# A change to a kernel

A Trainium2 kernel in Tile. Each change is traced through the code before it is run; then its result is given, and at the end why.

## The reference

~~~python
import jax, jax.numpy as jnp
from jax import lax
import numpy as np
D_MODEL = 1024
BATCH = 1
SEQ = 2048
DEPTH = 1
CHUNK = 64
D_MIX = D_MODEL
HEAD_DIM = 64
N_HEADS_A = 8
N_HEADS_B = 8
D_A = N_HEADS_A * HEAD_DIM
D_B = N_HEADS_B * HEAD_DIM
SG_BLOCK = 128
Q_BLOCK = 128
D_FF = 2816
CONV_W = 3
EPS = 1e-6
D_IN = 2 * D_A + 3 * D_B + N_HEADS_B
kernel_name = "hymba_gmlp_fox_convffn"
def rms_norm(x, g):
    xf = x.astype(jnp.float32)
    y = xf * lax.rsqrt(jnp.mean(xf * xf, axis=-1, keepdims=True) + EPS)
    return (y * g.astype(jnp.float32)).astype(x.dtype)
def spatial_gating(u, v, ln_g, w_s, b_s):
    B, S, _ = u.shape
    n = S // SG_BLOCK
    v = v.reshape(B, n, SG_BLOCK, N_HEADS_A, HEAD_DIM)
    vf = v.astype(jnp.float32)
    mu = jnp.mean(vf, axis=-1, keepdims=True)
    var = jnp.mean(jnp.square(vf - mu), axis=-1, keepdims=True)
    vn = ((vf - mu) * lax.rsqrt(var + EPS) * ln_g.astype(jnp.float32)).astype(u.dtype)
    pos_chunk = jnp.arange(SG_BLOCK) // CHUNK
    mask = pos_chunk[:, None] >= pos_chunk[None, :]
    w = jnp.where(mask[None], w_s, 0).astype(u.dtype)
    mixed = jnp.einsum('hts,bnshd->bnthd', w, vn) + b_s.T.astype(u.dtype)[None, None, :, :, None]
    out = u.reshape(B, n, SG_BLOCK, N_HEADS_A, HEAD_DIM) * mixed
    return out.reshape(B, S, D_A)
def forgetting_attention(q, k, v, f_logit):
    B, S, H, Dh = q.shape
    n = S // Q_BLOCK
    scale = Dh ** -0.5
    c = jnp.cumsum(jax.nn.log_sigmoid(f_logit.astype(jnp.float32)), axis=1)
    c = c.transpose(0, 2, 1)
    qb = q.reshape(B, n, Q_BLOCK, H, Dh).transpose(1, 0, 3, 2, 4)
    cb = c.reshape(B, H, n, Q_BLOCK).transpose(2, 0, 1, 3)
    kpos = jnp.arange(S)
    def block(args):
        i, qi, ci = args
        s = jnp.einsum('bhtd,bshd->bhts', qi, k, preferred_element_type=jnp.float32) * scale
        s = s + ci[..., :, None] - c[:, :, None, :]
        qpos = i * Q_BLOCK + jnp.arange(Q_BLOCK)
        s = jnp.where(kpos[None, :] <= qpos[:, None], s, -jnp.inf)
        p = jax.nn.softmax(s, axis=-1)
        return jnp.einsum('bhts,bshd->bthd', p.astype(v.dtype), v)
    out = lax.map(block, (jnp.arange(n), qb, cb))
    return out.transpose(1, 0, 2, 3, 4).reshape(B, S, H * Dh)
def conv_ffn(h, w_up, w_conv, b_conv, w_down):
    a = h @ w_up
    C = a.shape[-1]
    a = lax.conv_general_dilated(
        a, w_conv[:, None, :].astype(a.dtype), window_strides=(1,),
        padding=[(CONV_W - 1, 0)], dimension_numbers=('NWC', 'WIO', 'NWC'),
        feature_group_count=C) + b_conv.astype(a.dtype)
    g, val = jnp.split(a, 2, axis=-1)
    return (jax.nn.silu(g) * val) @ w_down
def setup_inputs(seed: int = 0) -> dict:
    key = jax.random.key(seed)
    ks = jax.random.split(key, 14)
    L = DEPTH
    nrm = jax.random.normal
    return {
        "x": nrm(ks[0], (BATCH, SEQ, D_MODEL), jnp.float32),
        "norm_mix_g": 1.0 + 0.02 * nrm(ks[1], (L, D_MODEL), jnp.float32),
        "w_in": nrm(ks[2], (L, D_MODEL, D_IN), jnp.float32) * D_MODEL ** -0.5,
        "f_bias": 3.0 + 0.5 * nrm(ks[3], (L, N_HEADS_B), jnp.float32),
        "sg_ln_g": 1.0 + 0.02 * nrm(ks[4], (L, N_HEADS_A, HEAD_DIM), jnp.float32),
        "sg_w": nrm(ks[5], (L, N_HEADS_A, SG_BLOCK, SG_BLOCK), jnp.float32) * SG_BLOCK ** -0.5,
        "sg_b": 1.0 + 0.1 * nrm(ks[6], (L, N_HEADS_A, SG_BLOCK), jnp.float32),
        "w_out": nrm(ks[7], (L, D_MIX, D_MODEL), jnp.float32) * D_MIX ** -0.5,
        "norm_ffn_g": 1.0 + 0.02 * nrm(ks[8], (L, D_MODEL), jnp.float32),
        "w_up": nrm(ks[9], (L, D_MODEL, 2 * D_FF), jnp.float32) * D_MODEL ** -0.5,
        "w_conv": nrm(ks[10], (L, CONV_W, 2 * D_FF), jnp.float32) * CONV_W ** -0.5,
        "b_conv": 0.02 * nrm(ks[11], (L, 2 * D_FF), jnp.float32),
        "w_down": nrm(ks[12], (L, D_FF, D_MODEL), jnp.float32) * D_FF ** -0.5,
        "norm_final_g": 1.0 + 0.02 * nrm(ks[13], (D_MODEL,), jnp.float32),
    }
def reference(x, norm_mix_g, w_in, f_bias, sg_ln_g, sg_w, sg_b, w_out,
              norm_ffn_g, w_up, w_conv, b_conv, w_down, norm_final_g):
    B, S, _ = x.shape
    for l in range(DEPTH):
        h = rms_norm(x, norm_mix_g[l])
        z = h @ w_in[l]
        o = 0
        u_a = jax.nn.gelu(z[..., o:o + D_A], approximate=False); o += D_A
        v_a = jax.nn.gelu(z[..., o:o + D_A], approximate=False); o += D_A
        q_b = z[..., o:o + D_B].reshape(B, S, N_HEADS_B, HEAD_DIM); o += D_B
        k_b = z[..., o:o + D_B].reshape(B, S, N_HEADS_B, HEAD_DIM); o += D_B
        v_b = z[..., o:o + D_B].reshape(B, S, N_HEADS_B, HEAD_DIM); o += D_B
        f_logit = z[..., o:o + N_HEADS_B] + f_bias[l].astype(z.dtype)
        out_a = spatial_gating(u_a, v_a, sg_ln_g[l], sg_w[l], sg_b[l])
        out_b = forgetting_attention(q_b, k_b, v_b, f_logit)
        x = x + jnp.concatenate([out_a, out_b], axis=-1) @ w_out[l]
        x = x + conv_ffn(rms_norm(x, norm_ffn_g[l]), w_up[l], w_conv[l], b_conv[l], w_down[l])
    return rms_norm(x, norm_final_g)
_drawn_inputs = setup_inputs
def setup_inputs(seed=0):
    import zlib
    import numpy as np
    out = dict(_drawn_inputs(seed))
    spreads = {}
    factors = {'norm_mix_g': 3.347,
     'sg_ln_g': 7.966,
     'norm_ffn_g': 12.255,
     'b_conv': 24.799,
     'norm_final_g': 20.645,
     'sg_b': 2.865}
    for name, (base, spread) in spreads.items():
        noise = np.random.default_rng([zlib.crc32(name.encode()), seed]).standard_normal(out[name].shape)
        drawn = base * np.exp(spread * noise) if base else spread * noise
        out[name] = __import__('jax').numpy.asarray(drawn.astype(out[name].dtype))
    for name, factor in factors.items():
        out[name] = (out[name] * factor).astype(out[name].dtype)
    return out
~~~

## The kernel

This version passes the check below.

~~~python
from contextlib import ExitStack
import concourse.bass as bass
import concourse.tile as tile
from concourse import mybir
from concourse.masks import make_identity
from concourse._compat import with_exitstack
F32 = mybir.dt.float32
F32R = mybir.dt.float32r
BF16 = mybir.dt.bfloat16
AF = mybir.ActivationFunctionType
ALU = mybir.AluOpType
AX = mybir.AxisListType
PSUM = bass.MemoryType.PSUM
DRAM = bass.MemoryType.DRAM
P = 128
S = 2048
D = 1024
KC = D // P
DFF = 2816
NF = DFF // P
HALF = 1024
TB = 512
EPS = 1e-6
BIG = 1e30
DEPTH = {"tp": 2, "raw": 2}
def f32(ap):
    return ap.bitcast(F32)
class Block:
    def __init__(self, ctx, tc, a):
        self.ctx, self.tc, self.nc, self.a = ctx, tc, tc.nc, a
        self.uid = 0
        self.bufs = {}
        self.depth = dict(DEPTH)
    def nm(self, s):
        self.uid += 1
        return f"{s}_{self.uid}"
    def til(self, pool, shape, dt, tag, bufs=None):
        n = self.bufs.setdefault((pool, tag), bufs or self.depth.get(tag))
        kw = {} if n is None else {"bufs": n}
        return pool.tile(shape, dt, tag=tag, name=self.nm(tag), **kw)
    def bufs_for(self, **kw):
        self.depth.update(kw)
    def cast_pool(self, out, in_):
        self.nc.gpsimd.tensor_scalar(out, in_, 1.0, 0.0, ALU.mult, ALU.add)
    def load_unit(self, src, inner, eng=None):
        nc = self.nc
        raw = self.til(self.wpool, [P, 1024], F32, "raw")
        hi = self.til(self.wpool, [P, 1024], F32R, "whi")
        lo = self.til(self.wpool, [P, 1024], F32R, "wlo")
        v = lambda t: t.rearrange("p (a b) -> p a b", b=inner)
        nc.sync.dma_start(v(raw), src)
        self.cast_pool(hi, raw)
        (eng or nc.vector).tensor_tensor(lo, raw, f32(hi), op=ALU.subtract)
        return v(hi), v(lo)
    def rms_scale(self, pool, src, junk):
        nc = self.nc
        ss = self.til(pool, [P, 1], F32, "ss")
        nc.scalar.activation(junk, src, AF.Square, accum_out=ss)
        rs = self.til(pool, [P, 1], F32, "rs")
        nc.vector.tensor_scalar(rs, ss, 1.0 / D, EPS, ALU.mult, ALU.add)
        r = self.til(pool, [P, 1], F32, "rstd")
        nc.gpsimd.tensor_tensor(r, rs, self.mhalf[:, 0:1], op=ALU.pow)
        return r
    def transpose_split(self, pp, tag, rows, c, g, hi, lo):
        nc = self.nc
        ps = self.til(pp, [P, TB], F32, tag)
        for i in range(4):
            nc.tensor.transpose(ps[:, i * P:(i + 1) * P], rows[i][:, c * P:(c + 1) * P], self.ident)
        if g is None:
            nc.scalar.activation(hi, ps, AF.Copy)
            nc.vector.tensor_tensor(lo, ps, f32(hi), op=ALU.subtract)
        else:
            nc.scalar.activation(hi, ps, AF.Copy, scale=g)
            nc.vector.scalar_tensor_tensor(lo, ps, g, f32(hi), op0=ALU.mult, op1=ALU.subtract)
    def mm3(self, ps, ah, al, bh, bl, first=True, last=True):
        n = len(ah)
        mm = self.nc.tensor.matmul
        for k in range(n):
            mm(ps, lhsT=ah[k], rhs=bh[k], start=first and k == 0, stop=False)
            mm(ps, lhsT=ah[k], rhs=bl[k], start=False, stop=False)
            mm(ps, lhsT=al[k], rhs=bh[k], start=False, stop=last and k == n - 1)
    def constants(self):
        nc, a = self.nc, self.a
        cp = self.cpool = self.ctx.enter_context(self.tc.tile_pool(name="const", bufs=1))
        self.ident = cp.tile([P, P], F32, name="ident")
        make_identity(nc, self.ident)
        self.mhalf = cp.tile([P, 64], F32, name="mhalf")
        nc.gpsimd.memset(self.mhalf, -0.5)
        self.colA = cp.tile([P, 112], F32, name="colA")
        self.colB = cp.tile([P, 96], F32, name="colB")
        self.halo = cp.tile([P, 2 * NF, 2], F32, name="halo")
        nc.gpsimd.memset(self.halo, 0.0)
        with self.tc.tile_pool(name="cst", bufs=1) as st, self.tc.tile_pool(name="cps", bufs=1, space=PSUM) as pp:
            r0 = st.tile([112, P], F32, name="r0")
            r1 = st.tile([96, P], F32, name="r1")
            cv = a["w_conv"][0].rearrange("w (c p) -> w c p", p=P)
            nc.sync.dma_start(r0[0:8, :], a["norm_mix_g"][0].rearrange("(c p) -> c p", p=P))
            nc.sync.dma_start(r0[8:16, :], a["norm_ffn_g"][0].rearrange("(c p) -> c p", p=P))
            nc.sync.dma_start(r0[16:24, :], a["sg_b"][0])
            nc.sync.dma_start(r0[24:68, :], cv[0])
            nc.sync.dma_start(r0[68:112, :], cv[1])
            nc.sync.dma_start(r1[0:44, :], cv[2])
            nc.sync.dma_start(r1[44:88, :], a["b_conv"][0].rearrange("(c p) -> c p", p=P))
            nc.sync.dma_start(r1[88:96, :], a["sg_b"][0])
            p0 = pp.tile([P, 112], F32, name="p0")
            p1 = pp.tile([P, 96], F32, name="p1")
            nc.tensor.transpose(p0, r0, self.ident[:112, :112])
            nc.tensor.transpose(p1, r1, self.ident[:96, :96])
            nc.vector.tensor_copy(self.colA, p0)
            nc.vector.tensor_copy(self.colB, p1)
        self.g_mix = self.colA[:, 0:8]
        self.g_ffn = self.colA[:, 8:16]
        self.sgb = self.colA[:, 16:24]
        self.cw0 = self.colA[:, 24:68]
        self.cw1 = self.colA[:, 68:112]
        self.cw2 = self.colB[:, 0:44]
        self.cb = self.colB[:, 44:88]
    def scratch(self):
        dp = self.ctx.enter_context(self.tc.tile_pool(name="dram", bufs=1, space=DRAM))
        t = lambda n, s: [dp.tile(s, F32, name=f"{n}{i}") for i in range(2)]
        self.qh = t("qh", [8, 64, HALF])
        self.ql = t("ql", [8, 64, HALF])
        self.kh = t("kh", [8, 64, HALF])
        self.kl = t("kl", [8, 64, HALF])
        self.cn = t("cn", [8, 2, HALF])
        self.cc = t("cc", [8, 2, HALF])
        self.vd = t("vd", [HALF, 8, P])
        self.mixh = [dp.tile([D, TB], F32, name=f"mixh{i}") for i in range(4)]
        self.mixl = [dp.tile([D, TB], F32, name=f"mixl{i}") for i in range(4)]
        self.x1 = [dp.tile([TB, D], F32, name=f"x1_{i}") for i in range(4)]
    def phase_a(self):
        tc = self.tc
        with ExitStack() as es:
            self.tpool = es.enter_context(tc.tile_pool(name="hT", bufs=2))
            sp = es.enter_context(tc.tile_pool(name="apool", bufs=2))
            kp = es.enter_context(tc.tile_pool(name="aconst", bufs=1))
            pp = es.enter_context(tc.tile_pool(name="aps", bufs=1, space=PSUM))
            self.a_consts(kp, sp, pp)
            hT = [self.a_norm(0, b, sp, pp) for b in range(2)]
            for half in range(2):
                hT = self.a_half(half, hT, sp, kp, pp)
    def a_consts(self, kp, sp, pp):
        nc, a = self.nc, self.a
        w_in = a["w_in"][0].rearrange("(c p) n -> p c n", p=P)
        self.w_in = w_in
        wfr = kp.tile([P, 8, 8], F32, name="wfr")
        nc.sync.dma_start(wfr, w_in[:, :, 2560:2568])
        self.wf = kp.tile([P, 8, 16], F32R, name="wf")
        nc.vector.tensor_copy(self.wf[:, :, 0:8], wfr)
        nc.vector.tensor_tensor(self.wf[:, :, 8:16], wfr, f32(self.wf[:, :, 0:8]), op=ALU.subtract)
        self.fb = kp.tile([P, 8], F32, name="fb")
        nc.sync.dma_start(self.fb, a["f_bias"].broadcast_to([P, 8]))
        self.lng = kp.tile([P, 512], F32, name="lng")
        nc.sync.dma_start(self.lng, a["sg_ln_g"].rearrange("l h d -> l (h d)").broadcast_to([P, 512]))
        self.tri = kp.tile([P, 896], F32R, name="tri")
        tf = self.til(sp, [P, 1024], F32, "x", 4)[:, 0:896]
        nc.gpsimd.memset(tf, 1.0)
        nc.gpsimd.affine_select(out=tf, in_=tf, compare_op=ALU.is_ge, fill=0.0, base=-384,
                                pattern=[[1, 896]], channel_multiplier=-1)
        nc.vector.tensor_copy(self.tri, tf)
        self.carry = kp.tile([8, 1], F32, name="carry")
        nc.gpsimd.memset(self.carry, 0.0)
        sw = self.til(sp, [P, 1024], F32, "x", 4)
        nc.sync.dma_start(sw.rearrange("t (h s) -> t h s", h=8), a["sg_w"][0].rearrange("h t s -> t h s"))
        nc.gpsimd.memset(sw.rearrange("t (h s) -> t h s", h=8)[0:64, :, 64:128], 0.0)
        self.swh = kp.tile([P, 8, P], F32R, name="swh")
        self.swl = kp.tile([P, 8, P], F32R, name="swl")
        for q in range(2):
            ps = self.til(pp, [P, TB], F32, "tp", 2)
            for i in range(4):
                h = q * 4 + i
                nc.tensor.transpose(ps[:, i * P:(i + 1) * P], sw[:, h * P:(h + 1) * P], self.ident)
            hi = self.swh[:, 4 * q:4 * q + 4, :].rearrange("p a b -> p (a b)")
            lo = self.swl[:, 4 * q:4 * q + 4, :].rearrange("p a b -> p (a b)")
            nc.scalar.activation(hi, ps, AF.Copy)
            nc.vector.tensor_tensor(lo, ps, f32(hi), op=ALU.subtract)
    def a_norm(self, half, blk, sp, pp):
        nc = self.nc
        xs = []
        for i in range(4):
            t0 = half * HALF + blk * TB + i * P
            x = self.til(sp, [P, D], F32, "x", 4)
            nc.sync.dma_start(x, self.a["x"][0, t0:t0 + P, :])
            junk = self.til(sp, [P, D], BF16, "ln", 4)
            r = self.rms_scale(sp, x, junk)
            nc.gpsimd.tensor_scalar(x, x, r, 0.0, ALU.mult, ALU.add)
            xs.append(x)
        hi = self.til(self.tpool, [P, KC, TB], F32R, "thi", 2)
        lo = self.til(self.tpool, [P, KC, TB], F32R, "tlo", 2)
        for c in range(KC):
            self.transpose_split(pp, "tp", xs, c, self.g_mix[:, c:c + 1], hi[:, c, :], lo[:, c, :])
        return hi, lo
    def a_half(self, half, hT, sp, kp, pp):
        nc = self.nc
        ch = lambda t, sl: [t[:, k, sl] for k in range(KC)]
        for b in range(2):
            self.a_forget(half, b, hT[b], sp, pp)
        for kind, col in (("k", 1536), ("q", 1024)):
            for c in range(4):
                wh, wl = self.load_unit(self.w_in[:, :, col + c * P:col + (c + 1) * P], P)
                for b in range(2):
                    ps = self.til(pp, [P, TB], F32, "mm", 4)
                    self.mm3(ps, ch(wh, slice(0, P)), ch(wl, slice(0, P)),
                             ch(hT[b][0], slice(0, TB)), ch(hT[b][1], slice(0, TB)))
                    hi = self.til(sp, [P, TB], F32R, "st", 6)
                    lo = self.til(sp, [P, TB], F32R, "st", 6)
                    sc = -0.125 if kind == "q" else 1.0
                    nc.scalar.activation(hi, ps, AF.Copy, scale=sc)
                    nc.vector.scalar_tensor_tensor(lo, ps, sc, f32(hi), op0=ALU.mult, op1=ALU.subtract)
                    dh, dl = (self.qh, self.ql) if kind == "q" else (self.kh, self.kl)
                    tsl = slice(b * TB, (b + 1) * TB)
                    nc.sync.dma_start(dh[half][2 * c:2 * c + 2, :, tsl].rearrange("h d t -> (h d) t"), f32(hi))
                    nc.sync.dma_start(dl[half][2 * c:2 * c + 2, :, tsl].rearrange("h d t -> (h d) t"), f32(lo))
        def token_major(col):
            us = [self.load_unit(self.w_in[:, 2 * j:2 * j + 2, col:col + 512], 512) for j in range(4)]
            wh = [us[k // 2][0][:, k % 2, :] for k in range(KC)]
            wl = [us[k // 2][1][:, k % 2, :] for k in range(KC)]
            for t in range(8):
                ps = self.til(pp, [P, TB], F32, "mm", 4)
                tsl = slice((t % 4) * P, (t % 4 + 1) * P)
                self.mm3(ps, ch(hT[t // 4][0], tsl), ch(hT[t // 4][1], tsl), wh, wl)
                yield t, ps
        for t, ps in token_major(2048):
            v = self.til(sp, [P, 8, P], F32R, "vst", 1)
            pv = ps.rearrange("p (h d) -> p h d", h=8)
            nc.scalar.activation(v[:, :, 0:64], pv, AF.Copy)
            nc.vector.tensor_tensor(v[:, :, 64:128], pv, f32(v[:, :, 0:64]), op=ALU.subtract)
            nc.sync.dma_start(self.vd[half][t * P:(t + 1) * P], f32(v))
        u = self.til(kp, [P, 8, TB], F32, "u", 1)
        for t, ps in token_major(0):
            nc.scalar.activation(u[:, t, :], ps, AF.Gelu)
        vh = vl = None
        nxt = []
        for t, ps in token_major(512):
            if t % 4 == 0:
                vh = self.til(kp, [P, 4, TB], F32R, "vnh", 1)
                vl = self.til(kp, [P, 4, TB], F32R, "vnl", 1)
            self.a_layernorm(ps, vh[:, t % 4, :], vl[:, t % 4, :], sp)
            if t % 4 == 3:
                if half == 0:
                    nxt.append(self.a_norm(1, t // 4, sp, pp))
                self.a_gate(u[:, t - 3:t + 1, :], vh, vl, pp)
                self.a_mix(half * 2 + t // 4, u[:, t - 3:t + 1, :], sp, pp)
        return nxt
    def a_mix(self, blk, u, sp, pp):
        for c in range(4):
            hi = self.til(sp, [P, TB], F32R, "st", 6)
            lo = self.til(sp, [P, TB], F32R, "st", 6)
            self.transpose_split(pp, "tp", [u[:, i, :] for i in range(4)], c, None, hi, lo)
            cs = slice(c * P, (c + 1) * P)
            self.nc.sync.dma_start(self.mixh[blk][cs, :], f32(hi))
            self.nc.sync.dma_start(self.mixl[blk][cs, :], f32(lo))
    def a_gate(self, u, vh, vl, pp):
        nc = self.nc
        for h in range(8):
            ps = self.til(pp, [P, 4, 64], F32, "gt", 2)
            hs = slice(h * 64, (h + 1) * 64)
            nc.tensor.matmul(ps, lhsT=self.swh[:, h, :], rhs=vh[:, :, hs], start=True, stop=False)
            nc.tensor.matmul(ps, lhsT=self.swh[:, h, :], rhs=vl[:, :, hs], start=False, stop=False)
            nc.tensor.matmul(ps, lhsT=self.swl[:, h, :], rhs=vh[:, :, hs], start=False, stop=True)
            nc.vector.scalar_tensor_tensor(u[:, :, hs], ps, self.sgb[:, h:h + 1], u[:, :, hs],
                                           op0=ALU.add, op1=ALU.mult)
    def a_layernorm(self, ps, vh, vl, sp):
        nc = self.nc
        h3 = lambda t: t.rearrange("p (h d) -> p h d", h=8)
        v = self.til(sp, [P, TB], F32, "ln", 4)
        nc.scalar.activation(v, ps, AF.Gelu)
        st = self.til(sp, [P, 8], F32, "lns", 6)
        nc.vector.tensor_reduce(st, h3(v), axis=AX.X, op=ALU.add)
        mu = self.til(sp, [P, 8], F32, "lns", 6)
        nc.vector.tensor_scalar(mu, st, 1.0 / 64, None, ALU.mult)
        bc = lambda t: t.unsqueeze(2).broadcast_to([P, 8, 64])
        nc.vector.tensor_tensor(h3(v), h3(v), bc(mu), op=ALU.subtract)
        sq = self.til(sp, [P, TB], F32, "ln", 4)
        nc.scalar.activation(sq, v, AF.Square)
        s2 = self.til(sp, [P, 8], F32, "lns", 6)
        nc.vector.tensor_reduce(s2, h3(sq), axis=AX.X, op=ALU.add)
        nc.vector.tensor_scalar(s2, s2, 1.0 / 64, EPS, ALU.mult, ALU.add)
        r = self.til(sp, [P, 8], F32, "lns", 6)
        nc.gpsimd.tensor_tensor(r, s2, self.mhalf[:, 0:8], op=ALU.pow)
        nc.vector.tensor_tensor(h3(v), h3(v), bc(r), op=ALU.mult)
        nc.gpsimd.tensor_tensor(v, v, self.lng, op=ALU.mult)
        self.cast_pool(vh, v)
        nc.vector.tensor_tensor(vl, v, f32(vh), op=ALU.subtract)
    def a_forget(self, half, b, hT, sp, pp):
        nc = self.nc
        pl = self.til(pp, [16, TB], F32, "gt", 2)
        for k in range(KC):
            nc.tensor.matmul(pl, lhsT=self.wf[:, k, :], rhs=hT[0][:, k, :], start=k == 0, stop=False)
            nc.tensor.matmul(pl, lhsT=self.wf[:, k, :], rhs=hT[1][:, k, :], start=False, stop=k == KC - 1)
        lg = self.til(sp, [16, TB], F32, "ln", 4)
        nc.scalar.activation(lg, pl, AF.Copy)
        pt = self.til(pp, [P, 4, 16], F32, "gt", 2)
        for i in range(4):
            nc.tensor.transpose(pt[:, i, :], lg[:, i * P:(i + 1) * P], self.ident[:16, :16])
        t = lambda: self.til(sp, [P, 4, 8], F32, "fs", 12)
        z0, z = t(), t()
        nc.vector.tensor_copy(z0, pt[:, :, 8:16])
        nc.vector.tensor_tensor(z, pt[:, :, 0:8], z0, op=ALU.add)
        nc.vector.tensor_tensor(z, z, self.fb.unsqueeze(1).broadcast_to([P, 4, 8]), op=ALU.add)
        az, e, u, d, ru, lu = t(), t(), t(), t(), t(), t()
        nc.scalar.activation(az, z, AF.Abs)
        nc.scalar.activation(e, az, AF.Exp, scale=-1.0)
        nc.vector.tensor_scalar(u, e, 1.0, None, ALU.add)
        nc.vector.scalar_tensor_tensor(d, u, -1.0, e, op0=ALU.add, op1=ALU.subtract)
        nc.vector.reciprocal(ru, u)
        nc.vector.tensor_tensor(d, d, ru, op=ALU.mult)
        nc.scalar.activation(lu, u, AF.Ln)
        nc.vector.tensor_tensor(lu, lu, d, op=ALU.subtract)
        nc.vector.scalar_tensor_tensor(lu, z, 0.0, lu, op0=ALU.min, op1=ALU.subtract)
        lh = self.til(sp, [P, 4, 8], F32R, "fr", 4)
        ll = self.til(sp, [P, 4, 8], F32R, "fr", 4)
        nc.vector.tensor_copy(lh, lu)
        nc.vector.tensor_tensor(ll, lu, f32(lh), op=ALU.subtract)
        pc = self.til(pp, [8, TB], F32, "gt", 2)
        for i in range(4):
            w = self.tri[:, 384 - P * i:384 - P * i + TB]
            nc.tensor.matmul(pc, lhsT=lh[:, i, :], rhs=w, start=i == 0, stop=False)
            nc.tensor.matmul(pc, lhsT=ll[:, i, :], rhs=w, start=False, stop=i == 3)
        c = self.til(sp, [8, TB], F32, "ln", 4)
        nc.vector.tensor_scalar(c, pc, self.carry, None, ALU.add)
        nc.vector.tensor_copy(self.carry, c[:, TB - 1:TB])
        tsl = slice(b * TB, (b + 1) * TB)
        for sc, dst in ((1.0, self.cc), (-1.0, self.cn)):
            rh = self.til(sp, [8, TB], F32R, "st", 6)
            rl = self.til(sp, [8, TB], F32R, "st", 6)
            nc.scalar.activation(rh, c, AF.Copy, scale=sc)
            nc.vector.scalar_tensor_tensor(rl, c, sc, f32(rh), op0=ALU.mult, op1=ALU.subtract)
            nc.sync.dma_start(dst[half][:, 0, tsl], f32(rh))
            nc.sync.dma_start(dst[half][:, 1, tsl], f32(rl))
    def phase_bc(self):
        tc = self.tc
        with ExitStack() as es:
            cp = es.enter_context(tc.tile_pool(name="cpool", bufs=1))
            pp = es.enter_context(tc.tile_pool(name="bcps", bufs=1, space=PSUM))
            with ExitStack() as eb:
                bp = eb.enter_context(tc.tile_pool(name="bpool", bufs=1))
                kp = eb.enter_context(tc.tile_pool(name="bconst", bufs=1))
                self.b_consts(kp)
                for _ in self.b_half(0, bp, pp):
                    pass
                fill = self.c_half(0, cp, pp)
                for _ in self.b_half(1, bp, pp):
                    next(fill, None)
                for _ in fill:
                    pass
            for _ in self.c_half(1, cp, pp):
                pass
    def b_consts(self, kp):
        nc = self.nc
        self.nrow = 10
        self.bufs_for(s=3, t=2, o=1, mm=2)
        mask = self.mask = kp.tile([P, TB], F32, name="mask")
        nc.gpsimd.memset(mask, 0.0)
        nc.gpsimd.affine_select(out=mask, in_=mask, compare_op=ALU.is_ge, fill=BIG, base=384,
                                pattern=[[-1, TB]], channel_multiplier=1)
        self.M1 = [kp.tile([P, TB], F32R, name=f"m1_{j}") for j in range(6)]
        self.T1 = [kp.tile([P, TB], F32R, name=f"t1_{i}") for i in range(2)]
        self.nm1 = self.nt1 = 0
        for m in self.M1:
            nc.gpsimd.memset(f32(m[64:128, :]), 0.0)
            nc.sync.dma_start(f32(m[66:68, :]), self.ones_d)
        for t in self.T1:
            nc.gpsimd.memset(f32(t[64:128, :]), 0.0)
            nc.gpsimd.memset(f32(t[64:66, :]), 1.0)
    def b_half(self, half, bp, pp):
        nc = self.nc
        for h in range(8):
            M1, M2, V = [], [], []
            for j in range(2 * half + 2):
                hf, sl = j // 2, slice((j % 2) * TB, (j % 2 + 1) * TB)
                m1 = self.M1[self.nm1 % 6]
                self.nm1 += 1
                nc.sync.dma_start(f32(m1[0:64, :]), self.kh[hf][h, :, sl])
                nc.sync.dma_start(f32(m1[64:66, :]), self.cc[hf][h, :, sl])
                m2 = self.til(bp, [P, TB], F32R, "m2", 6)
                nc.sync.dma_start(f32(m2[0:64, :]), self.kh[hf][h, :, sl])
                nc.sync.dma_start(f32(m2[64:128, :]), self.kl[hf][h, :, sl])
                v = self.til(bp, [P, 4, P], F32R, "v", 6)
                nc.sync.dma_start(f32(v), self.vd[hf][sl, h, :].rearrange("(c p) d -> p c d", p=P))
                M1.append(m1)
                M2.append(m2)
                V.append(v)
            for tb in (2 * half, 2 * half + 1):
                self.b_piece(h, tb, self.T1[self.nt1 % 2], M1, M2, V, bp, pp)
                self.nt1 += 1
                yield
    def b_piece(self, h, tb, t1, M1, M2, V, bp, pp):
        nc = self.nc
        hf, sl = tb // 2, slice((tb % 2) * TB, (tb % 2 + 1) * TB)
        nc.sync.dma_start(f32(t1[0:64, :]), self.qh[hf][h, :, sl])
        nc.sync.dma_start(f32(t1[66:68, :]), self.cn[hf][h, :, sl])
        t2 = self.til(bp, [P, TB], F32R, "t2", 2)
        nc.sync.dma_start(f32(t2[0:64, :]), self.ql[hf][h, :, sl])
        nc.sync.dma_start(f32(t2[64:128, :]), self.qh[hf][h, :, sl])
        rows = []
        for tt in range(4):
            ts = slice(tt * P, (tt + 1) * P)
            N = tb * TB + (tt + 1) * P
            row = [self.til(bp, [P, HALF], F32, "row", self.nrow) for _ in range(0, N, HALF)]
            mn = self.til(bp, [P, 4], F32, "mn", 6)
            for sb in range(tb + 1):
                n = TB if sb < tb else (tt + 1) * P
                ps = self.til(pp, [P, TB], F32, "s")
                nc.tensor.matmul(ps[:, :n], lhsT=t1[:, ts], rhs=M1[sb][:, :n], start=True, stop=False)
                nc.tensor.matmul(ps[:, :n], lhsT=t2[:, ts], rhs=M2[sb][:, :n], start=False, stop=True)
                init = mn[:, sb - 1:sb] if sb else 3.0e38
                o = (sb % 2) * TB
                dst = row[sb // 2][:, o:o + n]
                if sb < tb:
                    nc.vector.tensor_scalar(dst, ps, 1.0, init, ALU.mult, ALU.min, accum_out=mn[:, sb:sb + 1])
                else:
                    o = 384 - tt * P
                    nc.vector.tensor_tensor_reduce(dst, ps[:, :n], self.mask[:, o:], 1.0, init,
                                                   ALU.add, ALU.min, mn[:, sb:sb + 1])
            sm = self.til(bp, [P, 4], F32, "sm", 6)
            for i, r in enumerate(row):
                n = min(HALF, N - i * HALF)
                nc.scalar.activation(r[:, :n], r[:, :n], AF.Exp, scale=-1.0, bias=mn[:, tb:tb + 1],
                                     accum_out=sm[:, i:i + 1])
            tot = sm[:, 0:1]
            if len(row) == 2:
                tot = sm[:, 2:3]
                nc.vector.tensor_tensor(tot, sm[:, 0:1], sm[:, 1:2], op=ALU.add)
            nc.vector.reciprocal(sm[:, 3:4], tot)
            for i, r in enumerate(row):
                n = min(HALF, N - i * HALF)
                nc.gpsimd.tensor_scalar(r[:, :n], r[:, :n], sm[:, 3:4], 0.0, ALU.mult, ALU.add)
            rows.append(row)
        po = self.til(pp, [P, TB], F32, "o")
        ns = 4 * tb + 4
        for sc in range(ns):
            j = max(0, sc - 4 * tb)
            pt = self.til(pp, [P, TB], F32, "t")
            for tt in range(j, 4):
                nc.tensor.transpose(pt[:, tt * P:(tt + 1) * P],
                                    rows[tt][sc // 8][:, (sc % 8) * P:(sc % 8 + 1) * P], self.ident)
            ph = self.til(bp, [P, TB], F32R, "ph", 3)
            pl = self.til(bp, [P, TB], F32R, "pl", 3)
            c = slice(j * P, TB)
            nc.scalar.activation(ph[:, c], pt[:, c], AF.Copy)
            nc.vector.tensor_tensor(pl[:, c], pt[:, c], f32(ph[:, c]), op=ALU.subtract)
            v = V[sc // 4][:, sc % 4, :]
            nc.tensor.matmul(po[:, c], lhsT=v, rhs=ph[:, c], start=sc == 0, stop=False)
            nc.tensor.matmul(po[:, c], lhsT=v, rhs=pl[:, c], start=False, stop=sc == ns - 1)
        tmp = self.til(bp, [64, TB], F32, "tmp", 1)
        nc.scalar.activation(tmp, po[64:128, :], AF.Copy)
        nc.vector.tensor_tensor(tmp, po[0:64, :], tmp, op=ALU.add)
        oh = self.til(bp, [64, TB], F32R, "oh", 1)
        ol = self.til(bp, [64, TB], F32R, "ol", 1)
        self.cast_pool(oh, tmp)
        nc.gpsimd.tensor_tensor(ol, tmp, f32(oh), op=ALU.subtract)
        cs = slice(512 + h * 64, 512 + (h + 1) * 64)
        nc.sync.dma_start(self.mixh[tb][cs, :], f32(oh))
        nc.sync.dma_start(self.mixl[tb][cs, :], f32(ol))
    def c_half(self, half, cp, pp):
        nc = self.nc
        w_out = self.a["w_out"][0].rearrange("(c p) n -> p c n", p=P)
        for blk in (2 * half, 2 * half + 1):
            mh, ml = [], []
            for k in range(0, KC, 2):
                ks = slice(k * P, (k + 2) * P)
                for lst, src, tag in ((mh, self.mixh, "mhi"), (ml, self.mixl, "mlo")):
                    m = self.til(cp, [P, 2, TB], F32R, tag, 5)
                    nc.sync.dma_start(f32(m), src[blk][ks, :].rearrange("(c p) t -> p c t", p=P))
                    lst += [m[:, 0, :], m[:, 1, :]]
            for col in range(2):
                cs = slice(col * 512, (col + 1) * 512)
                us = [self.load_unit(w_out[:, 2 * j:2 * j + 2, cs], 512, nc.gpsimd) for j in range(4)]
                wh = [us[k // 2][0][:, k % 2, :] for k in range(KC)]
                wl = [us[k // 2][1][:, k % 2, :] for k in range(KC)]
                for t in range(4):
                    ts = slice(t * P, (t + 1) * P)
                    t0 = blk * TB + t * P
                    x = self.til(cp, [P, TB], F32, "x1", 3)
                    nc.sync.dma_start(x, self.a["x"][0, t0:t0 + P, cs])
                    ps = self.til(pp, [P, TB], F32, "mm")
                    self.mm3(ps, [m[:, ts] for m in mh], [m[:, ts] for m in ml], wh, wl)
                    nc.vector.tensor_tensor(x, ps, x, op=ALU.add)
                    nc.sync.dma_start(self.x1[blk][ts, cs], x)
                    yield
    def phase_d(self):
        tc = self.tc
        with ExitStack() as es:
            self.tpool = es.enter_context(tc.tile_pool(name="hT2", bufs=2))
            self.accp = es.enter_context(tc.tile_pool(name="acc", bufs=8))
            dp = es.enter_context(tc.tile_pool(name="dpool", bufs=1))
            pp = es.enter_context(tc.tile_pool(name="dps", bufs=1, space=PSUM))
            self.gfin = self.til(dp, [P, D], F32, "gfin", 1)
            self.nc.sync.dma_start(self.gfin, self.a["norm_final_g"].unsqueeze(0).broadcast_to([P, D]))
            self.bufs_for(mm=3, dn=3, tp=2)
            hT = [self.d_norm(0, b, dp, pp) for b in range(2)]
            for half in range(2):
                hT = self.d_half(half, hT, dp, pp)
    def d_norm(self, half, b, dp, pp):
        nc = self.nc
        rows = []
        for i in range(4):
            x = self.til(dp, [P, D], F32, "h2", 4)
            nc.sync.dma_start(x, self.x1[2 * half + b][i * P:(i + 1) * P, :])
            junk = self.til(dp, [P, D], BF16, "a", 4)
            r = self.rms_scale(dp, x, junk)
            nc.gpsimd.tensor_scalar(x, x, r, 0.0, ALU.mult, ALU.add)
            rows.append(x)
        hi = self.til(self.tpool, [P, KC, TB], F32R, "thi", 2)
        lo = self.til(self.tpool, [P, KC, TB], F32R, "tlo", 2)
        for c in range(KC):
            self.transpose_split(pp, "tp", rows, c, self.g_ffn[:, c:c + 1], hi[:, c, :], lo[:, c, :])
        return hi, lo
    def d_up(self, f, wg, wv, hT, b, dp, pp):
        nc = self.nc
        outs = []
        for ch, (wh, wl) in ((f, wg), (NF + f, wv)):
            ps = self.til(pp, [P, TB], F32, "mm")
            self.mm3(ps, [wh[:, k, :] for k in range(KC)], [wl[:, k, :] for k in range(KC)],
                     [hT[b][0][:, k, :] for k in range(KC)], [hT[b][1][:, k, :] for k in range(KC)])
            t = self.til(dp, [P, TB], F32, "t", 4)
            a = self.til(dp, [P, TB + 2], F32, "a", 4)
            cc = slice(ch, ch + 1)
            nc.scalar.activation(a[:, 2:TB + 2], ps, AF.Copy)
            nc.vector.tensor_copy(a[:, 0:2], self.halo[:, ch, :])
            nc.vector.tensor_copy(self.halo[:, ch, :], a[:, TB:TB + 2])
            nc.scalar.activation(t, ps, AF.Identity, scale=self.cw2[:, cc], bias=self.cb[:, cc])
            nc.vector.scalar_tensor_tensor(t, a[:, 1:TB + 1], self.cw1[:, cc], t, op0=ALU.mult, op1=ALU.add)
            nc.vector.scalar_tensor_tensor(t, a[:, 0:TB], self.cw0[:, cc], t, op0=ALU.mult, op1=ALU.add)
            outs.append(t)
        g, v = outs
        nc.scalar.activation(g, g, AF.Silu)
        nc.vector.tensor_tensor(v, g, v, op=ALU.mult)
        hi = self.til(dp, [P, TB], F32R, "ahi", 6)
        lo = self.til(dp, [P, TB], F32R, "alo", 6)
        self.cast_pool(hi, v)
        nc.vector.tensor_tensor(lo, v, f32(hi), op=ALU.subtract)
        return hi, lo
    def d_down(self, act, dn, acc, pp):
        nc = self.nc
        G = len(act)
        for t in range(4):
            ts = slice(t * P, (t + 1) * P)
            for col in range(2):
                cs = slice(col * 512, (col + 1) * 512)
                ps = self.til(pp, [P, TB], F32, "dn")
                self.mm3(ps, [a[0][:, ts] for a in act], [a[1][:, ts] for a in act],
                         [d[0][:, 0, cs] for d in dn], [d[1][:, 0, cs] for d in dn])
                ac = acc[t][:, cs]
                nc.vector.tensor_tensor(ac, ps, ac, op=ALU.add)
    def d_half(self, half, hT, dp, pp):
        nc = self.nc
        w_up = self.a["w_up"][0].rearrange("(c p) n -> p c n", p=P)
        w_down = self.a["w_down"][0].rearrange("(f p) n -> p f n", p=P)
        acc = []
        for t in range(8):
            x = self.til(self.accp, [P, D], F32, "acc")
            nc.sync.dma_start(x, self.x1[2 * half + t // 4][(t % 4) * P:(t % 4 + 1) * P, :])
            acc.append(x)
        G = 2
        late = None
        nxt = []
        for f0 in range(0, NF, G):
            act = [[], []]
            for f in range(f0, f0 + G):
                wg = self.load_unit(w_up[:, :, f * P:(f + 1) * P], P)
                wv = self.load_unit(w_up[:, :, DFF + f * P:DFF + (f + 1) * P], P)
                for b in range(2):
                    act[b].append(self.d_up(f, wg, wv, hT, b, dp, pp))
                    if late:
                        late()
                        late = None
                    if half == 0 and f == NF - 1:
                        nxt.append(self.d_norm(1, b, dp, pp))
            dn = [self.load_unit(w_down[:, f:f + 1, :], D) for f in range(f0, f0 + G)]
            self.d_down(act[0], dn, acc[0:4], pp)
            late = lambda a=act[1], d=dn: self.d_down(a, d, acc[4:8], pp)
        late()
        for t in range(8):
            t0 = half * HALF + t * P
            o = self.til(dp, [P, D], F32, "h2", 4)
            r = self.rms_scale(dp, acc[t], o)
            nc.vector.scalar_tensor_tensor(o, acc[t], r, self.gfin, op0=ALU.mult, op1=ALU.mult)
            nc.sync.dma_start(self.out[t0:t0 + P, :], o)
        return nxt
@with_exitstack
def block_kernel(ctx, tc, ins, out):
    nc = tc.nc
    b = Block(ctx, tc, ins)
    b.out = out[0]
    b.constants()
    b.scratch()
    dp = ctx.enter_context(tc.tile_pool(name="dram1", bufs=1, space=DRAM))
    b.ones_d = dp.tile([2, TB], F32, name="ones_d")
    with tc.tile_pool(name="onesp", bufs=1) as op:
        ones = op.tile([2, TB], F32, name="ones")
        nc.gpsimd.memset(ones, 1.0)
        nc.sync.dma_start(b.ones_d, ones)
    b.wpool = ctx.enter_context(tc.tile_pool(name="wpool", bufs=5))
    b.phase_a()
    b.phase_bc()
    b.phase_d()
_INS = ["x", "norm_mix_g", "w_in", "f_bias", "sg_ln_g", "sg_w", "sg_b", "w_out",
        "norm_ffn_g", "w_up", "w_conv", "b_conv", "w_down", "norm_final_g"]
def kernel(**inputs):
    import numpy as _np
    import concourse.bacc as _bacc
    import concourse.tile as _tile
    from concourse import mybir as _mybir
    from concourse.bass_utils import run_bass_kernel_spmd as _run
    nc = _bacc.Bacc("TRN2", target_bir_lowering=False, num_devices=1)
    arrays, args = {}, {}
    for name in _INS:
        v = _np.ascontiguousarray(_np.asarray(inputs[name]))
        arrays[f"in_{name}_dram"] = v
        args[name] = nc.dram_tensor(f"in_{name}_dram", v.shape, _mybir.dt.from_np(v.dtype), kind="ExternalInput").ap()
    out = nc.dram_tensor("out_0_dram", (1, S, D), _mybir.dt.float32, kind="ExternalOutput").ap()
    with _tile.TileContext(nc) as tc:
        block_kernel(tc, args, out)
    r = _run(nc, [arrays], core_ids=[0])
    return r.results[0]["out_0_dram"]
~~~

## The check

Each version is built for the chip and then run in the instruction-level simulator with its race detector on. The run must end, and the outputs must be finite and agree with the reference within bounds. A version can fail by a data race, a semaphore race, a deadlock, NaN or inf, wrong values, a read of memory that it has not written, or a refusal by the build. The simulator fills memory that was never written with NaN and refuses most reads of bytes that still belong to an earlier tile. Tile gives a tile its slot at its first write; tiles of one tag take their slots in the order in which the code first writes them, while other ready work may be reordered; a deadlock over slots is found when the kernel is built.

## Change 1, to the kernel above

~~~diff
--- before.py
+++ after.py
@@ -118,10 +118,8 @@
     def scratch(self):
         dp = self.ctx.enter_context(self.tc.tile_pool(name="dram", bufs=1, space=DRAM))
         t = lambda n, s: [dp.tile(s, F32, name=f"{n}{i}") for i in range(2)]
-        self.qh = t("qh", [8, 64, HALF])
-        self.ql = t("ql", [8, 64, HALF])
-        self.kh = t("kh", [8, 64, HALF])
-        self.kl = t("kl", [8, 64, HALF])
+        for n in ("qh", "ql", "kh", "kl"):
+            setattr(self, n, t(n, [512, HALF]))
         self.cn = t("cn", [8, 2, HALF])
         self.cc = t("cc", [8, 2, HALF])
         self.vd = t("vd", [HALF, 8, P])
@@ -204,13 +202,12 @@
                              ch(hT[b][0], slice(0, TB)), ch(hT[b][1], slice(0, TB)))
                     hi = self.til(sp, [P, TB], F32R, "st", 6)
                     lo = self.til(sp, [P, TB], F32R, "st", 6)
-                    sc = -0.125 if kind == "q" else 1.0
+                    sc = 0.125 if kind == "q" else 1.0
                     nc.scalar.activation(hi, ps, AF.Copy, scale=sc)
                     nc.vector.scalar_tensor_tensor(lo, ps, sc, f32(hi), op0=ALU.mult, op1=ALU.subtract)
-                    dh, dl = (self.qh, self.ql) if kind == "q" else (self.kh, self.kl)
-                    tsl = slice(b * TB, (b + 1) * TB)
-                    nc.sync.dma_start(dh[half][2 * c:2 * c + 2, :, tsl].rearrange("h d t -> (h d) t"), f32(hi))
-                    nc.sync.dma_start(dl[half][2 * c:2 * c + 2, :, tsl].rearrange("h d t -> (h d) t"), f32(lo))
+                    dst = (self.qh, self.ql) if kind == "q" else (self.kh, self.kl)
+                    for d, r in zip(dst, (hi, lo)):
+                        nc.sync.dma_start(d[half][c * P:(c + 1) * P, b * TB:(b + 1) * TB], f32(r))
         def token_major(col):
             us = [self.load_unit(self.w_in[:, 2 * j:2 * j + 2, col:col + 512], 512) for j in range(4)]
             wh = [us[k // 2][0][:, k % 2, :] for k in range(KC)]
@@ -337,6 +334,7 @@
                 bp = eb.enter_context(tc.tile_pool(name="bpool", bufs=1))
                 kp = eb.enter_context(tc.tile_pool(name="bconst", bufs=1))
                 self.b_consts(kp)
+                self.bufs_for(s=4, x=1, o=1, mm=2)
                 for _ in self.b_half(0, bp, pp):
                     pass
                 fill = self.c_half(0, cp, pp)
@@ -348,104 +346,146 @@
                 pass
     def b_consts(self, kp):
         nc = self.nc
-        self.nrow = 10
-        self.bufs_for(s=3, t=2, o=1, mm=2)
         mask = self.mask = kp.tile([P, TB], F32, name="mask")
         nc.gpsimd.memset(mask, 0.0)
-        nc.gpsimd.affine_select(out=mask, in_=mask, compare_op=ALU.is_ge, fill=BIG, base=384,
+        nc.gpsimd.affine_select(out=mask, in_=mask, compare_op=ALU.is_ge, fill=-BIG, base=384,
                                 pattern=[[-1, TB]], channel_multiplier=1)
-        self.M1 = [kp.tile([P, TB], F32R, name=f"m1_{j}") for j in range(6)]
-        self.T1 = [kp.tile([P, TB], F32R, name=f"t1_{i}") for i in range(2)]
+        self.rowsel = kp.tile([8, 4, P], F32, name="rowsel")
+        nc.gpsimd.memset(self.rowsel, 1.0)
+        for base, mult in ((0, 1), (1, -1)):
+            nc.gpsimd.affine_select(out=self.rowsel, in_=self.rowsel, compare_op=ALU.is_ge, fill=0.0, base=base,
+                                    pattern=[[-2 * mult, 4], [0, P]], channel_multiplier=mult)
+        ones = kp.tile([P, 64], F32, name="ones64")
+        nc.gpsimd.memset(ones, 1.0)
+        self.ones_r = kp.tile([P, 64], F32R, name="ones_r")
+        nc.vector.tensor_copy(self.ones_r, ones)
+        self.M1 = [kp.tile([P, HALF], F32R, name=f"m1_{j}") for j in range(4)]
+        self.T1 = [kp.tile([P, TB], F32R, name=f"t1_{i}") for i in range(3)]
         self.nm1 = self.nt1 = 0
         for m in self.M1:
             nc.gpsimd.memset(f32(m[64:128, :]), 0.0)
-            nc.sync.dma_start(f32(m[66:68, :]), self.ones_d)
+            nc.gpsimd.memset(f32(m[64:66, :]), 1.0)
+            nc.gpsimd.memset(f32(m[96:104, :]), 1.0)
         for t in self.T1:
             nc.gpsimd.memset(f32(t[64:128, :]), 0.0)
-            nc.gpsimd.memset(f32(t[64:66, :]), 1.0)
+            nc.sync.dma_start(f32(t[66:68, :]), self.ones_d)
     def b_half(self, half, bp, pp):
-        nc = self.nc
+        todo = None
         for h in range(8):
-            M1, M2, V = [], [], []
-            for j in range(2 * half + 2):
-                hf, sl = j // 2, slice((j % 2) * TB, (j % 2 + 1) * TB)
-                m1 = self.M1[self.nm1 % 6]
-                self.nm1 += 1
-                nc.sync.dma_start(f32(m1[0:64, :]), self.kh[hf][h, :, sl])
-                nc.sync.dma_start(f32(m1[64:66, :]), self.cc[hf][h, :, sl])
-                m2 = self.til(bp, [P, TB], F32R, "m2", 6)
-                nc.sync.dma_start(f32(m2[0:64, :]), self.kh[hf][h, :, sl])
-                nc.sync.dma_start(f32(m2[64:128, :]), self.kl[hf][h, :, sl])
-                v = self.til(bp, [P, 4, P], F32R, "v", 6)
-                nc.sync.dma_start(f32(v), self.vd[hf][sl, h, :].rearrange("(c p) d -> p c d", p=P))
-                M1.append(m1)
-                M2.append(m2)
-                V.append(v)
+            kv = [self.b_keys(h, j, bp) for j in range(half + 1)]
             for tb in (2 * half, 2 * half + 1):
-                self.b_piece(h, tb, self.T1[self.nt1 % 2], M1, M2, V, bp, pp)
-                self.nt1 += 1
-                yield
-    def b_piece(self, h, tb, t1, M1, M2, V, bp, pp):
+                q = self.b_max(h, tb, kv, bp, pp)
+                if todo:
+                    self.b_mix(*todo, bp, pp)
+                    yield
+                todo = (h, tb, kv, q)
+        self.b_mix(*todo, bp, pp)
+        yield
+    def b_keys(self, h, j, bp):
+        nc = self.nc
+        m1 = self.M1[self.nm1 % 4]
+        self.nm1 += 1
+        hs = slice(h * 64, (h + 1) * 64)
+        nc.sync.dma_start(f32(m1[0:64, :]), self.kh[j][hs, :])
+        nc.sync.dma_start(f32(m1[66:68, :]), self.cn[j][h])
+        m2 = self.til(bp, [P, HALF], F32R, "m2", 4)
+        nc.sync.dma_start(f32(m2[0:64, :]), self.kh[j][hs, :])
+        nc.sync.dma_start(f32(m2[64:128, :]), self.kl[j][hs, :])
+        v = self.til(bp, [P, 8, P], F32R, "v", 4)
+        nc.sync.dma_start(f32(v), self.vd[j][:, h, :].rearrange("(c p) d -> p c d", p=P))
+        return m1, m2, v
+    def b_max(self, h, tb, kv, bp, pp):
         nc = self.nc
         hf, sl = tb // 2, slice((tb % 2) * TB, (tb % 2 + 1) * TB)
-        nc.sync.dma_start(f32(t1[0:64, :]), self.qh[hf][h, :, sl])
-        nc.sync.dma_start(f32(t1[66:68, :]), self.cn[hf][h, :, sl])
-        t2 = self.til(bp, [P, TB], F32R, "t2", 2)
-        nc.sync.dma_start(f32(t2[0:64, :]), self.ql[hf][h, :, sl])
-        nc.sync.dma_start(f32(t2[64:128, :]), self.qh[hf][h, :, sl])
-        rows = []
+        t1 = self.T1[self.nt1 % 3]
+        self.nt1 += 1
+        hs = slice(h * 64, (h + 1) * 64)
+        nc.sync.dma_start(f32(t1[0:64, :]), self.qh[hf][hs, sl])
+        nc.sync.dma_start(f32(t1[64:66, :]), self.cc[hf][h, :, sl])
+        t2 = self.til(bp, [P, TB], F32R, "t2", 3)
+        nc.sync.dma_start(f32(t2[0:64, :]), self.ql[hf][hs, sl])
+        nc.sync.dma_start(f32(t2[64:128, :]), self.qh[hf][hs, sl])
+        mx = self.til(bp, [P, 4], F32, "mx", 3)
         for tt in range(4):
             ts = slice(tt * P, (tt + 1) * P)
-            N = tb * TB + (tt + 1) * P
-            row = [self.til(bp, [P, HALF], F32, "row", self.nrow) for _ in range(0, N, HALF)]
-            mn = self.til(bp, [P, 4], F32, "mn", 6)
+            part = self.til(bp, [P, 4], F32, "part", 4)
             for sb in range(tb + 1):
                 n = TB if sb < tb else (tt + 1) * P
+                o = (sb % 2) * TB
+                m1, m2, _ = kv[sb // 2]
                 ps = self.til(pp, [P, TB], F32, "s")
-                nc.tensor.matmul(ps[:, :n], lhsT=t1[:, ts], rhs=M1[sb][:, :n], start=True, stop=False)
-                nc.tensor.matmul(ps[:, :n], lhsT=t2[:, ts], rhs=M2[sb][:, :n], start=False, stop=True)
-                init = mn[:, sb - 1:sb] if sb else 3.0e38
-                o = (sb % 2) * TB
-                dst = row[sb // 2][:, o:o + n]
+                nc.tensor.matmul(ps[:, :n], lhsT=t1[0:96, ts], rhs=m1[0:96, o:o + n], start=True, stop=False)
+                nc.tensor.matmul(ps[:, :n], lhsT=t2[:, ts], rhs=m2[:, o:o + n], start=False, stop=True)
+                dst = mx[:, tt:tt + 1] if tb == 0 else part[:, sb:sb + 1]
                 if sb < tb:
-                    nc.vector.tensor_scalar(dst, ps, 1.0, init, ALU.mult, ALU.min, accum_out=mn[:, sb:sb + 1])
+                    nc.vector.tensor_reduce(dst, ps, axis=AX.X, op=ALU.max)
                 else:
-                    o = 384 - tt * P
-                    nc.vector.tensor_tensor_reduce(dst, ps[:, :n], self.mask[:, o:], 1.0, init,
-                                                   ALU.add, ALU.min, mn[:, sb:sb + 1])
-            sm = self.til(bp, [P, 4], F32, "sm", 6)
-            for i, r in enumerate(row):
-                n = min(HALF, N - i * HALF)
-                nc.scalar.activation(r[:, :n], r[:, :n], AF.Exp, scale=-1.0, bias=mn[:, tb:tb + 1],
-                                     accum_out=sm[:, i:i + 1])
-            tot = sm[:, 0:1]
-            if len(row) == 2:
-                tot = sm[:, 2:3]
-                nc.vector.tensor_tensor(tot, sm[:, 0:1], sm[:, 1:2], op=ALU.add)
-            nc.vector.reciprocal(sm[:, 3:4], tot)
-            for i, r in enumerate(row):
-                n = min(HALF, N - i * HALF)
-                nc.gpsimd.tensor_scalar(r[:, :n], r[:, :n], sm[:, 3:4], 0.0, ALU.mult, ALU.add)
-            rows.append(row)
+                    junk = self.til(bp, [P, TB], BF16, "junk", 1)
+                    nc.vector.tensor_tensor_reduce(junk[:, :n], ps[:, :n], self.mask[:, 384 - tt * P:], 1.0, -3.0e38,
+                                                   ALU.add, ALU.max, dst)
+            if tb:
+                nc.vector.tensor_reduce(mx[:, tt:tt + 1], part[:, 0:tb + 1], axis=AX.X, op=ALU.max)
+        m8 = self.til(bp, [P, 4, 2], F32R, "m8", 2)
+        nc.vector.tensor_scalar(m8[:, :, 0], mx, -1.0, None, ALU.mult)
+        nc.vector.scalar_tensor_tensor(m8[:, :, 1], mx, -1.0, f32(m8[:, :, 0]), op0=ALU.mult, op1=ALU.subtract)
+        pm = self.til(pp, [8, P], F32, "x")
+        nc.tensor.transpose(pm, f32(m8).rearrange("p a b -> p (a b)"), self.ident)
+        nc.vector.tensor_tensor(t1[96:104, :].rearrange("p (a b) -> p a b", a=4),
+                                pm.unsqueeze(1).broadcast_to([8, 4, P]), self.rowsel, op=ALU.mult)
+        return t1, t2
+    def b_mix(self, h, tb, kv, q, bp, pp):
+        nc = self.nc
+        t1, t2 = q
         po = self.til(pp, [P, TB], F32, "o")
         ns = 4 * tb + 4
+        late = []
+        acc = None
+        def pv():
+            sc, c, ph, pl = late.pop(0)
+            v = kv[sc // 8][2][:, sc % 8, :]
+            nc.tensor.matmul(po[:, c], lhsT=v, rhs=ph[:, c], start=sc == 0, stop=False)
+            nc.tensor.matmul(po[:, c], lhsT=v, rhs=pl[:, c], start=False, stop=sc == ns - 1)
         for sc in range(ns):
             j = max(0, sc - 4 * tb)
-            pt = self.til(pp, [P, TB], F32, "t")
-            for tt in range(j, 4):
-                nc.tensor.transpose(pt[:, tt * P:(tt + 1) * P],
-                                    rows[tt][sc // 8][:, (sc % 8) * P:(sc % 8 + 1) * P], self.ident)
+            c = slice(j * P, TB)
+            m1, m2, _ = kv[sc // 8]
+            ks = slice((sc % 8) * P, (sc % 8 + 1) * P)
+            ps = self.til(pp, [P, TB], F32, "s")
+            nc.tensor.matmul(ps[:, c], lhsT=m1[:, ks], rhs=t1[:, c], start=True, stop=False)
+            nc.tensor.matmul(ps[:, c], lhsT=m2[:, ks], rhs=t2[:, c], start=False, stop=True)
+            if sc == 0:
+                e = acc = self.til(bp, [P, TB], F32, "acc", 2)
+            else:
+                e = self.til(bp, [P, TB], F32, "e", 3)
+            nc.scalar.activation(e[:, c], ps[:, c], AF.Exp)
+            if sc >= 4 * tb:
+                d = e[:, j * P:(j + 1) * P]
+                nc.gpsimd.affine_select(out=d, in_=d, compare_op=ALU.is_ge, fill=0.0, base=0,
+                                        pattern=[[1, P]], channel_multiplier=-1)
             ph = self.til(bp, [P, TB], F32R, "ph", 3)
             pl = self.til(bp, [P, TB], F32R, "pl", 3)
-            c = slice(j * P, TB)
-            nc.scalar.activation(ph[:, c], pt[:, c], AF.Copy)
-            nc.vector.tensor_tensor(pl[:, c], pt[:, c], f32(ph[:, c]), op=ALU.subtract)
-            v = V[sc // 4][:, sc % 4, :]
-            nc.tensor.matmul(po[:, c], lhsT=v, rhs=ph[:, c], start=sc == 0, stop=False)
-            nc.tensor.matmul(po[:, c], lhsT=v, rhs=pl[:, c], start=False, stop=sc == ns - 1)
+            nc.scalar.activation(ph[:, c], e[:, c], AF.Copy)
+            nc.vector.tensor_tensor(pl[:, c], e[:, c], f32(ph[:, c]), op=ALU.subtract)
+            if sc:
+                nc.gpsimd.tensor_tensor(acc[:, c], acc[:, c], e[:, c], op=ALU.add)
+            late.append((sc, c, ph, pl))
+            if len(late) > 1:
+                pv()
+        while late:
+            pv()
+        ah = self.til(bp, [P, TB], F32R, "ph", 3)
+        al = self.til(bp, [P, TB], F32R, "pl", 3)
+        nc.scalar.activation(ah, acc, AF.Copy)
+        nc.vector.tensor_tensor(al, acc, f32(ah), op=ALU.subtract)
+        pr = self.til(pp, [64, TB], F32, "x")
+        nc.tensor.matmul(pr, lhsT=self.ones_r, rhs=ah, start=True, stop=False)
+        nc.tensor.matmul(pr, lhsT=self.ones_r, rhs=al, start=False, stop=True)
+        rc = self.til(bp, [64, TB], F32, "rc", 1)
+        nc.vector.reciprocal(rc, pr)
         tmp = self.til(bp, [64, TB], F32, "tmp", 1)
         nc.scalar.activation(tmp, po[64:128, :], AF.Copy)
         nc.vector.tensor_tensor(tmp, po[0:64, :], tmp, op=ALU.add)
+        nc.gpsimd.tensor_tensor(tmp, tmp, rc, op=ALU.mult)
         oh = self.til(bp, [64, TB], F32R, "oh", 1)
         ol = self.til(bp, [64, TB], F32R, "ol", 1)
         self.cast_pool(oh, tmp)
~~~

### Trace

1. The hunks in order.
 - `scratch` and the q/k store: `qh`, `ql`, `kh`, `kl` become `[512, HALF]`, written as `c * P:(c + 1) * P`; the q scale becomes `+0.125`.
 - `phase_bc`: depths become `s=4, x=1, o=1, mm=2`.
 - `b_consts`: the mask fill becomes `-BIG`; `rowsel` and `ones_r` are new; there are 4 `M1` of `[P, HALF]` and 3 `T1`; the constant rows move.
 - `b_half` / `b_keys`: one-step software pipeline, tags `m2` 4, `v` 4.
 - `b_max`: row maxima only, written into `t1[96:104]`.
 - `b_mix`: transposed scores, `AF.Exp`, causal `affine_select`, sums through `ones_r`, a reciprocal at the end.

2. Do the DRAM rows agree? For c=0, rows 0..127 are heads 0 and 1; for c=3, rows 384..511 are heads 6 and 7. The reader takes `slice(h * 64, (h + 1) * 64)`, so head 7 reads 448..511. Both halves b=0,1 fill columns 0..1023. `self.cn[j][h]` is `[2, HALF]`, and `m1[66:68, :]` has the same shape. Agreed.

3. What does the product hold? `m1` has k in 0..63, ones in 64..65 and -c in 66..67. `t1` has q, then +c in 64..65, then ones by DMA in 66..67. The sum is q·k/8 + c_t - c_s. Rows 68..95 are zero on both sides by the memset of 64..127. `m1[96:104]` is 1; rows 104..127 are zero. `m2`/`t2` add ql·kh + qh·kl. The score matches the reference.

4. Are stale maxima read by `b_max`? It takes `lhsT=t1[0:96, ts], rhs=m1[0:96, o:o + n]`, which excludes 96..103. A 96-partition contraction also occurs in the constants' transpose of `r1`. Memsets start at 64 and 96.

5. Is `rowsel` right? First pass: p - 2a >= 0. Second: 1 - p + 2a >= 0. Block a keeps rows 2a and 2a+1. `m8` flattened has column 2a+b, b=0 high and b=1 low part of -mx. After the transpose, `pm[2a+b, i]` lands at `t1[96+2a+b, a*128+i]`. For a=0 rows 96, 97; for a=3 rows 102, 103. With ones in `m1`, each query column receives exactly its own -mx. Operands: `pm` is the only PSUM input, `rowsel` is SBUF, both start at partition 0; VectorE may read that pair.

6. Are all maxima written? tb=0: `dst` is `mx[:, tt:tt + 1]`, straight from the masked reduce; `part` is never written or read, so it takes no slot. tb=1: `part` columns 0 and 1 are written, then 0:2 read. tb=3: columns 0..3. Mask width at tt=0 is 512-384=128=n; at tt=3, 512=n. The condition 384 - col + p >= 0 gives s <= tt*128+p. The BF16 `junk` holds only the discarded elementwise output; the accumulator column is FP32, and a slightly rounded maximum would cancel in the normalisation.

7. Do the rotations hold? In half 1 each head takes two `M1`, two `m2` and two `v`; the pending head keeps two more, four in all. Head h+1 reuses the buffers of head h-1, whose last `b_mix` was issued during head h. Half 0 takes 8 buffers, and 8 % 4 = 0. `T1` and `t2` need two live out of three. No slot is wanted by an instruction that its own holder waits for.

8. PSUM: 4+1+1+2 = 8 banks. `x` serves `pm`, freed by its multiply, then `pr`, freed by the reciprocal; `po` is freed by the two reads into `tmp`. `b_half(1)` yields 16 times and `c_half(0)` has 16 pieces. SBUF falls: about 86+18 KiB before, about 69+26.5 KiB now.

9. Does accumulation in `po` survive narrowed columns? sc=0 always has j=0, so `start` covers all 512 columns; later narrower matmuls add. `late` keeps order, and the last has `stop`. `acc` is written in full at sc=0, and later parts add to `acc[:, c]`. The Trainium skill says the first matmul clears the bank's bits, and no second `start` enters that bank before evacuation.

10. Is the exponent bounded? `mx` is the maximum over causal keys only. In `b_mix`, the diagonal square is exponentiated before any mask: `nc.scalar.activation(e[:, c], ps[:, c], AF.Exp)`, and only then does `affine_select` put 0.0 where t - s < 0. Before the change, the mask was added ahead of the exponential and the masked minimum bounded it. For s > t the argument is q·k/8 + (c_t - c_s) - mx, and c_t - c_s is positive because c falls.

11. How large can it get? `norm_mix_g` is multiplied by 3.347, so z has a spread of about 3.35, and the forget logit is about 3 ± 3.35. The mean of -log_sigmoid is then about 0.47 per token: the positive part of N(-3, 3.35) gives 0.34 and the curve near zero 0.13. Over 115 tokens this is near 54, with a spread near 10. q·k/8 has a spread of 3.347² ≈ 11.2. A causal maximum near 12 leaves an argument of about 42 with a spread of about 16. FP32 exp overflows above 88.7, some 2.8 spreads away. There are 8 heads × 16 diagonal squares, each with hundreds of pairs more than 100 tokens apart: about fifty thousand trials at a quarter of a percent. Heads whose `f_bias` is drawn near 2 decay faster still. Overflow somewhere is practically certain.

12. Where does that inf go? It lies only in `d`, the strictly noncausal triangle. `affine_select` has `fill=0.0` and selects, so `ph`, `pl` and `acc`, all ordered after it on the same tile, would see zero. Subdiagonal columns are fully causal and stay at or below about 1. The final output would thus be finite; the inf sits in an intermediate written by ScalarE. The Trainium skill describes a high-saturation segment for exp without giving its value for large finite inputs, so the printed material does not exclude inf there.

13. Remaining places: `affine_select` keeps t - s >= 0 with s on partitions, correct. `pr` gives the total on 64 partitions; `rc` multiplies `tmp` on GpSimd, both in SBUF. The causal sum includes the maximum term, so it is near 1 or more and the reciprocal is finite.

14. Weighing: layout, indices, slots and banks close. The one open fault is the exponential taken before the causal mask with these enlarged gains, which should write inf on the way on any schedule. Whether it counts decides the verdict, since the select removes it before use. The forecast is an inf met at the `AF.Exp` of a diagonal square, with a real chance of passing if only outputs are judged.

Verdict before the run: it produces NaN or inf (chance of passing: 42 in 100).

### Result

The version produced NaN or inf.

~~~text
NonfiniteError: dt.float32@s_714_4184_set+256:[[512, 128], [1, 256]]_acted has 1 nonfinite elements, 0.0030517578125%
~~~

## Trying a fix

Steps 10 to 12 found this fault. `s_714_4184_set+256:[[512, 128], [1, 256]]` is an `s` tile read from column 256, so j=2 in `b_mix`; `1 nonfinite elements` is one exponential overflowing. A repair must bound the diagonal square before `AF.Exp` and leave causal scores unchanged.

~~~diff
--- before.py
+++ after.py
@@ -458,4 +458,7 @@
             else:
                 e = self.til(bp, [P, TB], F32, "e", 3)
+            if sc >= 4 * tb:
+                sq = ps[:, j * P:(j + 1) * P]
+                nc.vector.tensor_scalar(sq, sq, 60.0, None, ALU.min)
             nc.scalar.activation(e[:, c], ps[:, c], AF.Exp)
             if sc >= 4 * tb:
~~~

Only the 128 diagonal columns hold noncausal pairs; capped at 60 they give at most about 1e26, finite, and `affine_select` then writes 0.0. Causal arguments stay near or below zero, so the cap leaves them alone. The new instruction reads and writes FP32 in the same PSUM tile, between the matmuls and ScalarE, and takes no slot. The remaining risk is a numerical fault in later pieces that the early stop hid; the trace makes that unlikely. Chance of passing: 88 in 100.

The patched version passed the check.

The patched version passed, though it was not run on a chip. The run confirms that capping the diagonal square before `AF.Exp` removes the overflow and that no later fault was hidden behind it. The patch removes the reported overflow and keeps the change whole; it adds one VectorE step between those matmuls and ScalarE. It does not alter what the final output is computed from: the capped entries are noncausal, and `affine_select` replaces them with 0.0 with or without the cap. The other printed `AF.Exp`, in `a_forget`, takes -|z| and needs no cap.

## Why change 1 failed

The rule comes from the message: a nonfinite value written by a ScalarE activation is refused, even if it is later replaced. A maximum over causal keys bounds the causal exponents alone, so the others need a bound of their own before the exponential. The first kernel was protected by adding its mask in `tensor_tensor_reduce` before its exponential.

On a chip, likely only the checker objects: `fill=0.0` replaces the square before `ph`, `pl` or `acc` reads it.

The trace in hindsight. Steps 10 to 12 decided it. Step 11 has a slip: "some 2.8 spreads away" should be (88.7 − 42)/16 ≈ 2.9, so "a quarter of a percent" should be about 0.18 percent. The rest of its estimate recounts: 0.34 + 0.13 = 0.47, and 8 × 16 × 378 = 48384 pairs. Its "causal maximum near 12" was a guess. The first result settles the doubt in steps 12 and 14: the simulator's exp gives a nonfinite value there, and an intermediate counts although the select would remove it. The patched version keeps that select and passes with the exponent capped.

To carry over. When a softmax is rewritten so that the causal mask follows the exponential, bound the exponent at the masked positions too, with the test's gains: a maximum over unmasked keys does not bound them, and this checker refuses an inf that a later select would erase.
